# A change to a kernel

A Trainium2 kernel in raw Bass. Each change is traced through the code before it is run; then its result is given, and at the end why.

## The inputs

From the reference program:

~~~python
D_MODEL = 1024
BATCH = 1
SEQ = 512
DEPTH = 2
HEAD_DIM = 64
SCALE = HEAD_DIM ** -0.5
ROPE_THETA = 10000.0
NORM_EPS = 1e-5
BAND = 128
A_HEADS = 8
A_KV_HEADS = 2
A_GROUP = A_HEADS // A_KV_HEADS
CMP_BLOCK = 32
CMP_STRIDE = 16
CMP_HIDDEN = 256
SEL_BLOCK = 64
SEL_TOPK = 16
NSA_WINDOW = 512
NSA_QBLOCK = 64
N_BRANCH = 3
B_HEADS = 8
B_KV_HEADS = 2
B_GROUP = B_HEADS // B_KV_HEADS
B_WINDOW = 128
C_HEADS = 16
C_PATTERNS = ((128, 1), (512, 4), (2048, 16))
A_Q = A_HEADS * HEAD_DIM
A_KV = A_KV_HEADS * HEAD_DIM
A_GATES = A_HEADS * N_BRANCH
B_Q = B_HEADS * HEAD_DIM
B_KV = B_KV_HEADS * HEAD_DIM
EVEN_IN = A_Q + 6 * A_KV + A_GATES + B_Q + 2 * B_KV
EVEN_MIX = A_Q + B_Q
ODD_IN = 3 * C_HEADS * HEAD_DIM
ODD_MIX = C_HEADS * HEAD_DIM
FFN_HIDDEN = -(-8 * D_MODEL // (3 * 256)) * 256
N_EVEN = (DEPTH + 1) // 2
N_ODD = DEPTH // 2
N_EVEN_2 = (DEPTH + 1) // 2
N_ODD_2 = DEPTH // 2
EPS = 1e-6
NEG_INF = -1e30
Q_BLOCK = 128
FOX_WIDTH = D_MODEL // 2
FOX_HEAD_DIM = 64
def setup_inputs(seed=0):
    out = dict(first_inputs(seed))
    for name, value in second_inputs(seed + 1).items():
        if name != "x":
            out[name + "_2"] = value
    return out
def setup_inputs(seed=0):
    import zlib
    import numpy as np
    out = dict(_drawn_inputs(seed))
    spreads = {}
    factors = {'attn_norm': 3.366,
     'cmp_pe_k': 8.0,
     'cmp_pe_v': 5.282,
     'sinks': 5.37,
     'g_mix_post_2': 2.758,
     'g_cross_pre_2': 3.58,
     'g_cross_post_2': 3.038,
     'g_ffn_pre_2': 2.822,
     'g_ffn_post_2': 4.235,
     'c_conv_b_2': 4.156,
     'c_b_a_2': 54.064,
     'c_b_i_2': 23.384}
    for name, (base, spread) in spreads.items():
        noise = np.random.default_rng([zlib.crc32(name.encode()), seed]).standard_normal(out[name].shape)
        drawn = base * np.exp(spread * noise) if base else spread * noise
        out[name] = __import__('jax').numpy.asarray(drawn.astype(out[name].dtype))
    for name, factor in factors.items():
        out[name] = (out[name] * factor).astype(out[name].dtype)
    return out
~~~

## The kernel

This version passes the check below. Parts that the changes do not touch are left out, as marked.

~~~python
from contextlib import ExitStack
import numpy as np
import concourse.bass as bass
from concourse import mybir
P = 128
D = 1024
KT = D // P
T = 512
TB = T // P
MEM = 256
MB = MEM // P
FF = 2816
# ... lines 13 to 18 left out
CW = CT * P
RING = 4
LEAD = RING - 1
CLASSIC = 2
SEGMENTS = {"a": 8, "b": 8, "c": 6}
QUADS = 7
# ... lines 25 to 34 left out
    for part, n in SEGMENTS.items():
# ... lines 36 to 43 left out
V_CHUNKS = {"in_e": 3, "qkv": 8, "ab_in": 4, "xkv0": 8, "xkv1": 8}
CHUNK0, BANK0 = {}, {}
PAIRS, PAIR0 = {}, {}
DONE = []
# ... lines 48 to 61 left out
TILES = {name: m - V_CHUNKS.get(name, 0) for name, m in LINEARS}
PAIRS_AT = {CHUNK0[name]: name for name in PAIRS}
PAIRS_END = {CHUNK0[name] + 2 * n: name for name, n in PAIRS.items()}
def product_done(name, pair, q):
    return DONE[CHUNK0[name]] + QUADS * (pair - 1) + q + 1
# ... lines 67 to 74 left out
CMP_CHUNKS = 8
# ... lines 76 to 82 left out
    at, pieces = v * CW, []
# ... lines 84 to 89 left out
REC = [("u", 4), ("u", 5), ("u", 6), ("l", 0), ("u", 7), ("l", 1), ("g", 0), ("g", 1), ("l", 2), ("l", 3),
# ... lines 91 to 93 left out
REC_BANK = {what: BANK0["rec"] + sum(4 if kind == "l" else 1 for kind, _ in REC[:p]) for p, what in enumerate(REC)}
# ... lines 95 to 108 left out
SUMS = ["in_e", "gu0", "qkv", "gu1", "final", "ab_in", "mem0", "ab_out", "xq0", "xo0", "gu2", "dn2",
        "c_u", "mem1", "c_out", "xq1", "xo1", "gu3", "dn3"]
TOGETHER = {"ab_in": 3, "gu2": 3, "c_u": 3, "gu3": 3, "c_out": 3}
ROWS = ["final", "ab_in", "xo0", "gu2", "dn2", "c_u", "xo1", "gu3", "dn3"]
ADDS = {name: KT - 2 if name in ROWS else KT - 1 for name in SUMS}
# ... lines 114 to 116 left out
    def at(self, n):
        return n if self.i is None else self.i * self.per + (n - self.base)
    def next(self):
        self.n += 1
        return self.at(self.n)
    def enter(self, i, first, per):
        self.i, self.per, self.base, self.before = i, per, first * per, self.n
# ... lines 124 to 129 left out
def two_stacks(nc, x_in, mem_in, weights, small_in, tables_in, rope_in, cmpmask_in, sel_dram, out):
# ... lines 131 to 133 left out
    with ctx:
# ... lines 135 to 140 left out
        w_hi = sb("w_hi", [P, RING, CW], f32r)
        w_lo = sb("w_lo", [P, RING, CW], f32r)
        xl = sb("xl", [P, KT, T], f32r)
        rope = sb("rope", [P, 2, T])
        rstd = sb("rstd", [P, T])
# ... lines 146 to 148 left out
        with nc.sbuf_tensor("gate_t", [P, TB, 24], f32) as gate_t:
# ... lines 150 to 154 left out
        tmpa = sb("tmpa", [P, 2, T])
        tmpb = sb("tmpb", [P, 2, T])
# ... lines 157 to 167 left out
        def place(name, shape, kib, dt=f32):
            if kib == 0:
                with nc.sbuf_tensor(name, shape, dt) as here:
                    return here
            with nc.sbuf_tensor(name + "_below", [P, int(kib * 256)], f32):
                with nc.sbuf_tensor(name, shape, dt) as here:
                    return here
        hh = place("hh", [P, KT, T], 0, f32r)
        hl = place("hl", [P, KT, T], 16, f32r)
        y_dn = place("y_dn", [P, KT, T], 32)
        x_f = place("x_f", [P, 2, T // 2], 32)
        t_f = place("t_f", [P, 2, 4, T // 2], 36)
# ... lines 180 to 186 stand in the diff
        s_c = place("s_c", [P, 2, 8, 32], 4)
        k_r0 = place("k_r0", [P, 3, T], 10)
# ... lines 189 to 223 left out
        y_mid = place("y_mid", [P, KT, T], 48)
# ... lines 225 to 236 left out
        ps = ctx.enter_context(nc.psum_tensor("ps", [P, 8, T], f32))
# ... lines 238 to 241 left out
        hi_ready = sem("hi_ready")
        lo_ready = sem("lo_ready")
        chunk_done = sem("chunk_done")
        evac_done = sem("evac_done")
# ... lines 246 to 262 left out
        silu_ready, prod_ready = sem("silu_ready"), sem("prod_ready")
        hh_ready, hl_ready = sem("hh_ready"), sem("hl_ready")
# ... lines 265 to 274 left out
        quad_lo, quad_lo_sum, sums_ready = sem("quad_lo"), sem("quad_lo_sum"), sem("sums_ready")
        ev_copied, ev_added = sem("ev_copied"), sem("ev_added")
        xg_ready, tf_ready, th_ready, tl_ready = sem("xg_ready"), sem("tf_ready"), sem("th_ready"), sem("tl_ready")
# ... lines 278 to 305 left out
        def step(*segs):
            at = 0
            for i, sg in enumerate(segs):
                nk, sunk = sg["two"][0]["nk"], sg["two"][0]["sink"] is not None
                first = at + (16 * i if sunk else 0)
                sg["at"], sg["weights"] = at, slice(first, first + nk)
                sg["sink_at"] = first - 1 if i else first + nk
                sg["exps"] = slice(first - (sunk and i > 0), first + nk + (sunk and i == 0))
                at += nk
            return list(segs)
        def width(st):
            return st[-1]["at"] + st[-1]["two"][0]["nk"]
        def side_by_side(two):
            places = [(a, *place) for a, u in enumerate(two) for place in u["places"]]
            return [places] if places[0][1] != slice(0, P) else [[place] for place in places]
# ... lines 321 to 328 stand in the diff
        def raw(name, pair, gate, half):
# ... lines 330 to 339 stand in the diff
            with engine.Fori(1, n // 2) as i:
                body(1, i)
                body(2, i)
            body(n - 1, None)
        def pair_at(value, i, per):
            return value if i is None else i * (2 * per) + (value - 2 * per)
# ... lines 346 to 362 left out
        def steps_layer0():
            def pair(branch, t, j):
                first = max(0, t - 1) if branch == "B" else 0
                nk = (t + 1 - first) * P
                which = {"sel": 0, "win": 1, "B": 2}[branch]
                mask = tab[:, T + 2 * P - nk:T + 2 * P] if branch == "B" else tab[:, T - nk:T]
                two = []
                for b, h in enumerate((j, j + 4)):
# ... lines 371 to 374 left out
                    at = 3 * h + which + 1
                    two.append(unit([(q, k)], nk, mask, SCALE, [(rows, j, vals)],
                                    sink=h if branch == "B" else None,
                                    gate=None if branch == "B" else gate_t[:, t, at:at + 1]))
# ... lines 379 to 477 left out
        def _(pool):
# ... lines 479 to 482 left out
            def lows(a, b):
# ... lines 484 to 494 left out
                if whole:
                    before = head // RING - 1
                    with pool.Fori(before, before + whole) as i:
                        for u in range(RING):
                            pool.wait_ge(hi_ready, i * RING + (u + 1 + RING + past))
                            pool.wait_ge(chunk_done, i * RING + (u + 1 + past))
# ... lines 501 to 503 left out
            def sum_up(name):
                first = list(TOGETHER).index(name) * (KT - 1)
                before = sum(ADDS[n] for n in SUMS[:SUMS.index(name)])
                for m in range(1, KT - 1):
                    pool.wait_ge(sq_ready, first + m + 1)
                    if m > 1:
                        pool.wait_ge(acc_ready, before + m - 1)
                    nc.gpsimd.tensor_tensor(acc[:], acc[:], tmpa[:, m % 2], ALU.add).then_inc(acc_ready, 1)
# ... lines 512 to 521 stand in the diff
                            last.then_inc(lo_ready, 2)
                        else:
                            last.then_inc(quad_lo, 1)
                each_pair(pool, name, body)
            def feed_forward_lows(f):
                for part in SEGMENTS:
                    quad_lows(f"pairs{f}{part}")
                    c0 = CHUNK0[f"dn{f}{part}"]
                    lows(c0, c0 + (LEAD if part == "c" else KT))
            pairs_seen = Seq()
            def attention(steps):
                for st in steps:
                    n = pairs_seen.next() - 1
                    pool.wait_ge(wgt_ready, n + 1)
                    for a in range(2):
                        for i, sg in enumerate(st):
# ... lines 538 to 540 left out
                            gate = ones[:, 0:1] if u["gate"] is None else u["gate"]
# ... lines 542 to 570 left out
        def _(pe):
# ... lines 572 to 746 left out
                                    last = nc.tensor.transpose(ps[:, PT_BANKS[a], tokens(sg["at"] // P + kb)],
                                                               pr[:, n % 8, first:first + P], ident[:])
# ... lines 749 to 879 left out
                    last = nc.tensor.matmul(ps[rows, g["bank"], tokens(j)], v_diag[:, a, j, :],
                                            pc_t[:, i % 2, a, :], start=False, stop=True)
                return last
            def first_values():
                c0 = in_e_chunk(TILES["in_e"] - 1) + 1
# ... lines 885 to 911 left out
            def quarter(q, k):
                if q in (0, 1, 5):
                    at = (slice(None), k + (0 if q == 0 else 4), slice(HALF if q == 5 else 0, T if q == 5 else HALF))
# ... lines 915 to 917 left out
            def pair_products(name, combined=None):
                def body(pair, i):
                    banks = dict(zip("abc", pair_banks(name, pair)))
                    g = PAIR0[name] + pair
                    def product_of(q, bank, begins, hook=None):
                        for k in range(4):
# ... lines 924 to 928 left out
                            nc.tensor.matmul(dst, quad(w_hi, name, q)[:, w], hi, start=begins and k == 0, stop=False,
                                             skip_group_check=True)
                            nc.tensor.matmul(dst, quad(w_hi, name, q)[:, w], lo, start=False, stop=False,
                                             skip_group_check=True)
                            last = nc.tensor.matmul(dst, quad(w_lo, name, q)[:, w], hi, start=False, stop=k == 3,
# ... lines 934 to 965 stand in the diff
                def combined(k):
                    pe.wait_ge(tl_ready, 4 * f + k + 1)
                for part, n in SEGMENTS.items():
                    pair_products(f"pairs{f}{part}", combined if part == "a" else None)
                    hl_s.n += n
                    def hidden_ready(k):
                        pe.wait_ge(hl_ready, hl_s.n - n + k + 1)
                    linear(f"dn{f}{part}", n, lambda m, k: (hh[:, k, :], hl[:, k, :]), ready=hidden_ready)
# ... lines 974 to 1095 left out
        def _(act):
            n_ = Shared()
            A = nc.scalar.activation
            act.dma_start(small[:], small_in).then_inc(small_in_sem, 16)
            def raw_in(c, i=None):
                act.wait_ge(w_in[c % RING], chunk_at(16 * (c // RING + 1), i, 16) - (0 if i is None else 16))
            def high_quad(name, pair, q, i=None):
                g, c = PAIR0[name] + pair, CHUNK0[name] + 2 * pair
# ... lines 1104 to 1112 stand in the diff
            def high(c):
                if c >= N_CHUNKS:
                    return
                for k in range(RING):
                    if c - k in PAIRS_AT:
                        for q in (2 * k, 2 * k + 1):
                            if q < QUADS:
                                high_quad(PAIRS_AT[c - k], 0, q)
                        return
                s = c % RING
                raw_in(c)
                if c >= RING:
                    act.wait_ge(chunk_done, slot_free(c))
                A(w_hi[:, s], w_raw[:, s], ACT.Copy).then_inc(hi_ready, 1)
# ... lines 1127 to 1145 left out
            def publish_first(m, gname):
                A(xh[:, m], x[:, m], ACT.Copy, scale=gain(gname, m)).then_inc(xh_ready, 1)
                ins = square_row(x[:, m], m)
# ... lines 1149 to 1153 left out
            def root_rows():
                act.wait_ge(var_done, n_.var.next())
                A(stat[:, 1], stat[:, 1], ACT.Sqrt).then_inc(sd_done, 1)
            def root(n=T):
                act.wait_ge(var_done, n_.var.next())
                A(tmpb[:, 0, 0:n], tmpb[:, 0, 0:n], ACT.Sqrt).then_inc(sd_done, 1)
            def steps(name):
                c0 = CHUNK0[name]
# ... lines 1162 to 1183 left out
            def value_tokens(name, dst, steps):
                c0, n_v = CHUNK0[name] + TILES[name], V_CHUNKS[name]
# ... lines 1186 to 1200 left out
            def attention(steps, hooks, hi=xh, begun=0):
                s0 = n_.pairs.n
                n_.pairs.n += len(steps)
                for s in range(begun, len(steps) + LAG):
                    def copy_turned():
# ... lines 1206 to 1210 left out
                        A(pt[:, n % 4, 0:nk], ps[:, PT_BANKS[1], 0:nk], ACT.Copy).then_inc(pt_copied[1], 1)
# ... lines 1212 to 1222 left out
            def exp_neg_abs(dst, src):
                act.wait_ge(act_in, n_.act_in.next())
# ... lines 1225 to 1231 stand in the diff
                A(t_hi[:, :, k], t_f[:, k % 2], ACT.Copy).then_inc(th_ready, 1)
                if k == 3:
                    n_.tl.n += 4
# ... lines 1235 to 1282 stand in the diff
                        if not last:
                            high_quad(name, pair + 1, q, i)
                        elif q % 2 == 1:
                            high(after + q // 2)
                    copy_part(pair, i, 0, 0, "a")
# ... lines 1288 to 1300 stand in the diff
                        hidden_high(pair, i)
                high_quad(name, 0, QUADS - 1)
                each_pair(act, name, body)
                n_.prod.n += n
            def feed_forward(f, last_part):
                for part in SEGMENTS:
                    pairs(f, part)
# ... lines 1308 to 1311 left out
            def down(f, after):
                for m in range(KT):
                    high(CHUNK0[f"dn{f}c"] + m + LEAD)
                    act.wait_ge(evac_done, BANK0[f"dn{f}c"] + m + 1)
# ... lines 1316 to 1354 left out
            for m in range(TILES["in_e"]):
# ... lines 1356 to 1373 left out
                if 2 <= m < 13:
                    src = q_p0[:, m - 5] if 5 <= m < 9 else rot0[:, m % 2, 0]
# ... lines 1376 to 1392 left out
            def cmp_copy(i):
# ... lines 1394 to 1396 left out
                A(pc_t[:, i % 2], ps[:, MISC, 256:512].rearrange("p (g q) -> p g q", g=2),
                  ACT.Copy).then_inc(cmp_copied, 1)
# ... lines 1399 to 1406 left out
            for t in range(TB):
                if t < TB - 1:
                    act.wait_ge(vtok_ps, n_.vtok.next())
                else:
                    act.wait_ge(chunk_done, DONE[v0 + V_CHUNKS["in_e"] - 1])
                A(v_t0[:, :, t, :], ps[:, 3 + t, 0:V0_COLS].rearrange("p (j c) -> p j c", j=3), ACT.Copy,
                  scale=stat[:, 2, t:t + 1]).then_inc(vtok_copied, 1)
            attention(U0, hooks_at((CMP_EXP, CMP_COPY), lambda i: lambda: cmp_exp(i), lambda i: lambda: cmp_copy(i)),
                      mix_h0, BEGUN0)
            def residual_out(name, gname):
# ... lines 1417 to 1427 stand in the diff
            for m, g in steps("qkv"):
                if m == 0:
                    root()
                    root_rows()
# ... lines 1432 to 1440 left out
            def final_squares():
                for m in range(KT):
# ... lines 1443 to 1445 left out
                    act.wait_ge(evac_done, BANK0["dn1c"] + m + 1)
                    ins = square_row(x[:, m], m)
# ... lines 1448 to 1590 left out
        def _(dve):
# ... lines 1592 to 1636 left out
            def inverse_rms(dst, eps, n=T):
                dve.wait_ge(ss_done, n_.ss.next())
                V.tensor_scalar(tmpb[:, 0, 0:n], ps[:, MISC, 0:n], 1.0 / D, eps, ALU.mult,
                                ALU.add).then_inc(var_done, 1)
                dve.wait_ge(sd_done, n_.sd.next())
                link(V.reciprocal(dst[:, 0:n], tmpb[:, 0, 0:n]))
# ... lines 1643 to 1654 left out
            def inverse_rms_kept(eps):
                inverse_rms_rows(eps)
                link(V.tensor_copy(rstd[:], ps[:, MISC, :]))
# ... lines 1658 to 1661 left out
            def scaled(dst, bank, n=T, r=rstd, rows=P):
                return V.tensor_tensor(dst, bank[0:rows, 0:n], r[0:rows, 0:n], ALU.mult)
# ... lines 1664 to 1686 left out
                V.tensor_tensor(dst, ps[:, g["bank"], :].rearrange("p (f q) -> p f q", f=4),
                                fp(hi)[:, rows, tokens(t)], ALU.subtract).then_inc(mixl_ready, 1)
            def attention(steps, hooks, hi=xh, lo=None):
                s0 = n_.pairs.n
                n_.pairs.n += len(steps)
                for s in range(len(steps) + LAG):
# ... lines 1693 to 1716 left out
                    if 1 <= s <= len(steps):
                        dve.wait_ge(p_ready, 2 * (s0 + s))
                        before, n_segs = (slot - 1) % 4, len(steps[s - 1])
# ... lines 1720 to 1725 left out
            def combine(k, gname):
                n = n_.tl.n + k
                dve.wait_ge(xg_ready, n + 1)
                if k >= 2:
                    dve.wait_ge(tl_ready, n - 1)
                t, lower, upper = t_f[:, k % 2], gain(gname, k), gain(gname, k + 4)
                first, second = slice(0, HALF), slice(HALF, T)
                n1 = mark(V.scalar_tensor_tensor(out=t[:, 0], in0=x[:, k, first], scalar=lower, in1=x_f[:, k % 2],
                                                 op0=ALU.mult, op1=ALU.subtract))
                V.scalar_tensor_tensor(out=t[:, 2], in0=x[:, k + 4, second], scalar=upper, in1=x_f[:, k % 2],
                                       op0=ALU.mult, op1=ALU.subtract)
                dve.wait_ge(dve_self, n1)
                link(V.scalar_tensor_tensor(out=t[:, 1], in0=x[:, k + 4, second], scalar=upper, in1=t[:, 0],
                                            op0=ALU.mult, op1=ALU.add))
                V.scalar_tensor_tensor(out=t[:, 3], in0=x[:, k + 4, first], scalar=upper, in1=t[:, 1],
                                       op0=ALU.mult, op1=ALU.subtract).then_inc(tf_ready, 1)
            def combined_low(k):
                dve.wait_ge(th_ready, n_.tl.n + k + 1)
                V.tensor_tensor(t_lo[:, :, k], t_f[:, k % 2], fp(t_hi)[:, :, k], ALU.subtract).then_inc(tl_ready, 1)
                if k == 3:
                    n_.tl.n += 4
            def sum_weights(name, pair, which, i=None):
                g, c = PAIR0[name] + pair, CHUNK0[name] + 2 * pair
                n = 4 * g
# ... lines 1750 to 1859 stand in the diff
            def down_part(f, part, evac):
                for m in range(KT):
                    dve.wait_ge(chunk_done, DONE[CHUNK0[f"dn{f}{part}"] + m])
                    evac(m, ps[:, (BANK0[f"dn{f}{part}"] + m) % 4, :]).then_inc(evac_done, 1)
                    if m == 4:
                        sums_of_first(f"pairs{f}{chr(ord(part) + 1)}")
            def feed_forward(f, first, more):
# ... lines 1867 to 1871 left out
            def down(f, evac, then):
                for m in range(KT):
                    dve.wait_ge(chunk_done, DONE[CHUNK0[f"dn{f}c"] + m])
                    evac(m, ps[:, (BANK0[f"dn{f}c"] + m) % 4, :]).then_inc(evac_done, 1)
                    if m:
                        then(m - 1)
                then(KT - 1)
            def residual(m, bank):
                return V.tensor_tensor(x[:, m], bank, x[:, m], ALU.add)
            def residual_out(name, gname):
                for m, bank in tiles(name):
# ... lines 1883 to 1894 stand in the diff
            V.tensor_scalar(negsink[:], col("sink", 0, 8), -1.0, None, ALU.mult)
            def decay_rates():
# ... lines 1897 to 1900 left out
                link(V.tensor_tensor(lp[:, 0], lp[:, 0], lp[:, 2], ALU.add))
                V.tensor_scalar(c4[:], lp[:, 0], 4.0, None, ALU.mult)
                link(V.tensor_scalar(c8[:], lp[:, 0], -8.0, None, ALU.mult))
            def first_low(m):
                dve.wait_ge(xh_ready, n_.xh.next())
                V.scalar_tensor_tensor(out=xl[:, m], in0=x[:, m], scalar=gain("attn0", m), in1=fp(xh)[:, m],
                                       op0=ALU.mult, op1=ALU.subtract).then_inc(xl_ready, 1)
# ... lines 1908 to 1910 left out
            for c in range(FIRST_TILES):
                dve.wait_ge(hi_ready, c + 1)
# ... lines 1913 to 2023 left out
            def x_updated(ins):
                ins.then_inc(x_ready, 1)
# ... lines 2026 to 2035 left out
            def add_normed(y, name, m):
                bank = ps[:, NORMED_BANKS[m % 2], :]
                if m >= 2:
                    dve.wait_ge(xl_ready, n_.xl.n)
# ... lines 2040 to 2046 stand in the diff
                    else:
                        dve.wait_ge(last_sq, n_.rows.n + 1)
# ... lines 2049 to 2056 stand in the diff
                for m in range(KT):
                    dve.wait_ge(chunk_done, DONE[CHUNK0[name] + m])
                    added_to(y)(m, ps[:, (BANK0[name] + m) % 4, :]).then_inc(evac_done, 1)
                    if m < KT - 1:
                        publish_square(m)
            def add_normed_rows(y, name, gname=None):
# ... lines 2063 to 2067 left out
                def add(m, n):
# ... lines 2069 to 2098 left out
            def memory_attention(e):
                for m, bank in tiles(f"xkv{e}"):
                    if m == 0:
                        inverse_rms(ps[:, RSTD_BANK, :], 1e-6)
                    scaled(k_x[:, m], bank, MEM, rstd_m).then_inc(evac_done, 1)
# ... lines 2104 to 2106 left out
                    dve.wait_ge(evac_done, BANK0[f"xkv{e}"] + m + 1)
# ... lines 2108 to 2110 left out
                for h in range(2):
                    dve.wait_ge(chunk_done, DONE[CHUNK0[f"xkv{e}"] + TILES[f"xkv{e}"] + 4 * h + 3])
                    for t in range(MB):
                        g = BANK0[f"xkv{e}"] + TILES[f"xkv{e}"] + MB * h + t
                        V.tensor_scalar(v_x[:, t, h * T:(h + 1) * T], ps[:, g % 4, :], stat[:, 2, t:t + 1], None,
                                        ALU.mult).then_inc(evac_done, 1)
                for m, bank in tiles(f"xq{e}"):
                    if m == 0:
                        inverse_rms(rstd, 1e-6)
                    scaled(q_x[:, m], bank).then_inc(evac_done, 1)
# ... lines 2121 to 2127 stand in the diff
                feed_forward(2 + e, copy_out(y_dn), added_to(y_dn))
                sums_out(f"dn{2 + e}c", y_dn)
                inverse_rms_rows(1e-6)
                add_normed_rows(y_dn, f"ffn_post{e}", None if e else "mix_pre1")
            def forget_sums():
                link(V.tensor_scalar(fw[:, 0], fw[:, 0], small[0:8, SMALL["bf"]], None, ALU.add))
# ... lines 2134 to 2141 left out
            for m, bank in tiles("ab_in"):
# ... lines 2143 to 2168 left out
                if kind == "u":
                    link(V.tensor_tensor(gated[:, j, 2:2 + T], gated[:, j, 2:2 + T], tmpb[:, m % 2], ALU.mult))
                    link(V.tensor_scalar(conv_f[:, j], gated[:, j, 2:2 + T], w(2), None, ALU.mult))
                    for a in (1, 0):
                        ins = V.scalar_tensor_tensor(out=conv_f[:, j], in0=gated[:, j, a:a + T], scalar=w(a),
# ... lines 2174 to 2344 left out
    part = lambda n: (512 + 128 * n, 640 + 128 * n)
    pairs = lambda base: [(base + 64 * h, base + 64 * h + 64) for j in range(4) for h in (j, j + 4)]
# ... lines 2347 to 2351 left out
        by_tile, at, parts = _chunks(ff(gate_up)), 0, []
# ... lines 2353 to 2367 left out
    first = np.empty((17 + CMP_CHUNKS, P, CW), np.float32)
    for m in range(TILES["in_e"]):
        first[in_e_chunk(m)] = by_tile[m]
    first[17 + CMP_CHUNKS - V_CHUNKS["in_e"]:] = values.reshape(P, -1, CW).transpose(1, 0, 2)
    for q in range(CMP_CHUNKS):
        first[cmp_chunk(q)] = moving[q]
# ... lines 2374 to 2426 left out
~~~

## The check

Each version is built for the chip and then run in the instruction-level simulator with its race detector on. The run must end, and the outputs must be finite and agree with the reference within bounds. A version can fail by a data race, a semaphore race, a deadlock, NaN or inf, wrong values, a read of memory that it has not written, or a refusal by the build. The simulator fills memory that was never written with NaN and refuses most reads of bytes that still belong to an earlier tile.

## Change 1, to the kernel above

~~~diff
--- before.py
+++ after.py
@@ -180,7 +180,7 @@
         ev = place("ev", [P, 3, T // 2], 48)
         t_hi = place("t_hi", [P, 4, 4, T // 2], 64, f32r)
         t_lo = place("t_lo", [P, 4, 4, T // 2], 80, f32r)
-        w_sum = place("w_sum", [P, 4, T], 96)
+        w_sum = place("w_sum", [P, 2, T], 96)
         z_c = place("z_c", [P, 2, T], 0)
         v_diag = place("v_diag", [P, 2, 4, HD], 0)
         pc_t = place("pc_t", [P, 2, 2, P], 2)
@@ -321,8 +321,9 @@
         def tokens(t):
             return slice(t * P, (t + 1) * P)
         HALF = T // 2
-        EV_FIRST = 8
-        SUM_OF = {2: 0, 3: 1, 4: 2, 5: 3}
+        EV_FIRST = 12
+        SUM_OF = {3: w_sum[:, 0], 4: w_sum[:, 1], 2: ps[:, 4, :], 5: ps[:, 5, :]}
+        ADDED = {"b": 1, "up0": 2, "a": 3, "c": 4, "up1": 5, "gate0": 6}
         def quad(w, name, q):
             first = (q % 2) * T
             return w[:, (CHUNK0[name] + q // 2) % RING, first:first + T]
@@ -330,10 +331,10 @@
             first = half * T
             return w_raw[:, (CHUNK0[name] + 2 * pair + gate) % RING, first:first + T]
         def pair_banks(name, pair):
-            if pair % 2 == 0:
-                return 4, 5, 6
             r = BANK0[name] % RING
-            return tuple((r + 1 + i) % RING for i in range(3))
+            return (r + 3 * (pair % 2)) % RING, (r + 1) % RING, (r + 2) % RING
+        def gate_bank(pair):
+            return ps[:, 6 + pair % 2, :]
         def each_pair(engine, name, body):
             n = PAIRS[name]
             body(0, None)
@@ -512,10 +513,10 @@
             def quad_lows(name):
                 def body(pair, i):
                     for q in range(QUADS):
-                        if q == 5:
+                        if q in (2, 5):
                             continue
                         pool.wait_ge(hi_ready, pair_at(product_done(name, pair, q), i, QUADS))
-                        src = w_sum[:, SUM_OF[q]] if q in SUM_OF else raw(name, pair, q == 6, q != 0)
+                        src = SUM_OF[q] if q in SUM_OF else raw(name, pair, q == 6, q != 0)
                         last = nc.gpsimd.tensor_tensor(quad(w_lo, name, q), src, quad(w_hi, name, q).bitcast(f32),
                                                        ALU.subtract)
                         if q == 6:
@@ -934,32 +935,39 @@
                                                     skip_group_check=True)
                         last.then_inc(chunk_done, 1)
                     def low_ready(q):
-                        n = 5 * g + q + 1
-                        pe.wait_ge(quad_lo, pair_at(n, i, 5))
-                    def added(n):
-                        pe.wait_ge(ev_added, pair_at(n + EV_FIRST, i, 4))
+                        n = 4 * g + {0: 1, 1: 2, 3: 3, 4: 4}[q]
+                        pe.wait_ge(quad_lo, pair_at(n, i, 4))
+                    def low_of_sum_ready(n):
+                        pe.wait_ge(quad_lo_sum, pair_at(2 * g + n, i, 2))
+                    def bank_free(bank):
+                        before = {"a": (2, "gate0"), "b": (1, "up0"), "c": (1, "up1")}[bank]
+                        pe.wait_ge(ev_added, pair_at(6 * (g - before[0]) + ADDED[before[1]] + EV_FIRST, i, 6))
+                        if pair == 0:
+                            pe.wait_ge(evac_done, BANK0[name] - {"a": 3, "b": 2, "c": 1}[bank])
+                        if pair == 1 and bank == "a":
+                            pe.wait_ge(evac_done, BANK0[name])
+                    def copied(n):
+                        pe.wait_ge(ev_copied, pair_at(3 * g + n, i, 3))
                     low_ready(0)
-                    added(4 * (g - 2) + 4)
-                    if pair == 1:
-                        pe.wait_ge(evac_done, BANK0[name])
+                    bank_free("a")
                     product_of(0, "a", True)
                     low_ready(1)
-                    added(4 * (g - 2) + 1)
+                    bank_free("b")
                     product_of(1, "b", True)
-                    low_ready(2)
-                    pe.wait_ge(ev_copied, pair_at(3 * g + 1, i, 3))
+                    low_of_sum_ready(1)
+                    copied(1)
                     product_of(2, "a", False, combined if pair == 0 else None)
                     low_ready(3)
-                    added(4 * (g - 2) + 3)
+                    bank_free("c")
                     product_of(3, "c", True)
                     low_ready(4)
-                    pe.wait_ge(ev_copied, pair_at(3 * g + 2, i, 3))
+                    copied(2)
                     product_of(4, "a", False)
-                    pe.wait_ge(quad_lo_sum, pair_at(g + 1, i, 1))
-                    pe.wait_ge(ev_copied, pair_at(3 * g + 3, i, 3))
+                    low_of_sum_ready(2)
+                    copied(3)
                     product_of(5, "c", False)
                     pe.wait_ge(lo_ready, pair_at(CHUNK0[name] + 2 * pair + 2, i, 2))
-                    added(4 * g + 2)
+                    pe.wait_ge(ev_added, pair_at(6 * g + ADDED["a"] + EV_FIRST, i, 6))
                     product_of(6, "a", False)
                 each_pair(pe, name, body)
             def segments(f):
@@ -1104,9 +1112,9 @@
                 if q in (0, 6):
                     raw_in(c + (q == 6), i)
                 if q in SUM_OF:
-                    n = 4 * g + {3: 1, 4: 2, 2: 3, 5: 4}[q]
+                    n = 4 * g + {3: 1, 4: 2, 2: 4, 5: 4}[q]
                     act.wait_ge(sums_ready, pair_at(n, i, 4))
-                src = w_sum[:, SUM_OF[q]] if q in SUM_OF else raw(name, pair, q == 6, q != 0)
+                src = SUM_OF[q] if q in SUM_OF else raw(name, pair, q == 6, q != 0)
                 free = product_done(name, pair - 1, q) if pair else quad_free(name, q)
                 act.wait_ge(chunk_done, pair_at(free, i, QUADS))
                 A(quad(w_hi, name, q), src, ACT.Copy).then_inc(hi_ready, 1)
@@ -1225,7 +1233,7 @@
                 A(dst, src, ACT.Exp, scale=-1.0).then_inc(act_out, 1)
             def gain_part(k, gname):
                 if k >= 2:
-                    act.wait_ge(tl_ready, n_.tl.n + k - 1)
+                    act.wait_ge(tf_ready, n_.tl.n + k - 1)
                 A(x_f[:, k % 2], x[:, k, HALF:T], ACT.Copy, scale=gain(gname, k)).then_inc(xg_ready, 1)
             def combined_high(k):
                 act.wait_ge(tf_ready, n_.tl.n + k + 1)
@@ -1235,48 +1243,55 @@
             def gate_up(f):
                 name = f"gu{f}"
                 c0, g0 = CHUNK0[name], BANK0[name]
+                gname = f"ffn{f}" if f < 2 else f"ffn_pre{f - 2}"
+                if name not in TOGETHER:
+                    high(c0 + LEAD)
+                combined_high(0)
+                gain_part(2, gname)
+                combined_high(1)
+                gain_part(3, gname)
+                if name in TOGETHER:
+                    root_rows()
+                    high(c0 + LEAD + 1)
+                else:
+                    root()
+                    high(c0 + LEAD + 1)
+                combined_high(2)
+                combined_high(3)
                 for j in range(CLASSIC):
-                    if j == 0 and name in TOGETHER:
-                        combined_high(0)
-                        gain_part(2, f"ffn_pre{f - 2}")
-                        root_rows()
-                        combined_high(1)
-                        gain_part(3, f"ffn_pre{f - 2}")
-                        high(c0 + LEAD + 1)
-                        combined_high(2)
-                        combined_high(3)
-                    elif j == 0:
-                        high(c0 + LEAD)
-                        high(c0 + 1 + LEAD)
-                        root()
-                    else:
+                    if j:
                         high(c0 + 2 * j + LEAD)
                         high(c0 + 2 * j + 1 + LEAD)
-                    act.wait_ge(evac_done, g0 + 2 * j + 2)
-                    A(tmpa[:, j % 2], tmpa[:, j % 2], ACT.Silu).then_inc(silu_ready, 1)
-                    act.wait_ge(prod_ready, n_.prod.next())
-                    A(hh[:, j, :], tmpb[:, j % 2], ACT.Copy).then_inc(hh_ready, 1)
+                    if j < CLASSIC - 1:
+                        classic_silu(f, j)
+                        classic_high(j)
+            def classic_silu(f, j):
+                act.wait_ge(evac_done, BANK0[f"gu{f}"] + 2 * j + 2)
+                A(tmpa[:, j % 2], tmpa[:, j % 2], ACT.Silu).then_inc(silu_ready, 1)
+            def classic_high(j):
+                act.wait_ge(prod_ready, n_.prod.next())
+                A(hh[:, j, :], tmpb[:, j % 2], ACT.Copy).then_inc(hh_ready, 1)
             def pairs(f, part):
                 name, after = f"pairs{f}{part}", CHUNK0[f"dn{f}{part}"]
                 n, j0 = PAIRS[name], CLASSIC if part == "a" else 0
-                done0 = n_.prod.n
+                done0 = n_.prod.n + (part == "a")
                 def copy_part(pair, i, which, q, bank):
                     g = PAIR0[name] + pair
                     act.wait_ge(chunk_done, pair_at(product_done(name, pair, q), i, QUADS))
-                    used = 4 * (g - 1) + (1, 3, 2)[which]
-                    act.wait_ge(ev_added, pair_at(used + EV_FIRST, i, 4))
+                    used = 6 * (g - 1) + ADDED["bca"[which]]
+                    act.wait_ge(ev_added, pair_at(used + EV_FIRST, i, 6))
                     A(ev[:, which], ps[:, pair_banks(name, pair)["abc".index(bank)], 0:HALF],
                       ACT.Copy).then_inc(ev_copied, 1)
                 def silu(pair, i):
                     g = PAIR0[name] + pair
-                    act.wait_ge(ev_added, pair_at(4 * g + 4 + EV_FIRST, i, 4))
-                    A(tmpa[:, pair % 2], tmpa[:, pair % 2], ACT.Silu).then_inc(silu_ready, 1)
+                    act.wait_ge(ev_added, pair_at(6 * g + ADDED["gate0"] + EV_FIRST, i, 6))
+                    A(gate_bank(pair), gate_bank(pair), ACT.Silu).then_inc(silu_ready, 1)
                 def hidden_high(pair, i):
                     act.wait_ge(prod_ready, pair_at(done0 + pair + 1, i, 1))
                     j = j0 + pair
                     dst = hh[:, j, :] if i is None else \
                         hh[:, bass.ds(i * 2 + (j - 2), 1), :].rearrange("p a t -> p (a t)")
-                    A(dst, tmpb[:, pair % 2], ACT.Copy).then_inc(hh_ready, 1)
+                    A(dst, gate_bank(pair), ACT.Copy).then_inc(hh_ready, 1)
                 def body(pair, i):
                     last = pair == n - 1
                     def ahead(q):
@@ -1288,13 +1303,18 @@
                     ahead(0)
                     if pair:
                         silu(pair - 1, i)
+                    elif part == "a":
+                        classic_silu(f, CLASSIC - 1)
                     ahead(1)
                     copy_part(pair, i, 1, 2, "a")
                     ahead(2)
+                    copy_part(pair, i, 2, 3, "c")
+                    ahead(3)
                     if pair:
                         hidden_high(pair - 1, i)
-                    copy_part(pair, i, 2, 3, "c")
-                    for q in range(3, QUADS):
+                    elif part == "a":
+                        classic_high(CLASSIC - 1)
+                    for q in range(4, QUADS):
                         ahead(q)
                     if last:
                         silu(pair, i)
@@ -1417,11 +1437,8 @@
                 for m, g in steps(name):
                     act.wait_ge(evac_done, g + 1)
                     publish(m, gname)
-                    if m >= 4:
-                        gain_part(m - 4, gname)
-                    if m >= 5:
-                        combined_high(m - 5)
-                combined_high(3)
+                gain_part(0, gname)
+                gain_part(1, gname)
             residual_out("out_e", "ffn0")
             gate_up(0)
             feed_forward(0, lambda: down(0, lambda m: publish(m, "attn1")))
@@ -1750,110 +1767,132 @@
                 if which == 3:
                     for a in (c, c + 1):
                         dve.wait_ge(w_in[a % RING], chunk_at(16 * (a // RING + 1), i, 16) - (0 if i is None else 16))
-                if g and which != 5:
-                    dve.wait_ge(quad_lo, pair_at(5 * (g - 1) + which + 1, i, 5))
+                if g and which in (3, 4):
+                    dve.wait_ge(quad_lo, pair_at(4 * (g - 1) + which, i, 4))
                 if which in (2, 5):
                     dve.wait_ge(sums_ready, pair_at(n + (1 if which == 2 else 3), i, 4))
-                dst = w_sum[:, SUM_OF[which]]
+                dst = SUM_OF[which]
                 if which == 3:
                     ins = V.scalar_tensor_tensor(out=dst, in0=raw(name, pair, 1, 0), scalar=-1.0,
                                                  in1=raw(name, pair, 1, 1), op0=ALU.mult, op1=ALU.subtract)
                 elif which == 4:
                     ins = V.tensor_tensor(dst, raw(name, pair, 0, 0), raw(name, pair, 1, 0), ALU.subtract)
                 elif which == 2:
-                    ins = V.scalar_tensor_tensor(out=dst, in0=w_sum[:, SUM_OF[3]], scalar=-1.0,
+                    ins = V.scalar_tensor_tensor(out=dst, in0=SUM_OF[3], scalar=-1.0,
                                                  in1=raw(name, pair, 0, 0), op0=ALU.mult, op1=ALU.subtract)
                 else:
-                    ins = V.tensor_tensor(dst, raw(name, pair, 0, 1), w_sum[:, SUM_OF[2]], ALU.subtract)
+                    ins = V.tensor_tensor(dst, raw(name, pair, 0, 1), SUM_OF[2], ALU.subtract)
                 ins.then_inc(sums_ready, 1)
-            def sums_of_first(name):
-                for which in (3, 4, 2, 5):
-                    sum_weights(name, 0, which)
-            def low_of_sum(name, pair, i=None):
-                dve.wait_ge(hi_ready, pair_at(product_done(name, pair, 5), i, QUADS))
-                V.tensor_tensor(quad(w_lo, name, 5), w_sum[:, SUM_OF[5]], quad(w_hi, name, 5).bitcast(f32),
+            def sums_of_first(name, which=(3, 4, 2, 5)):
+                for q in which:
+                    sum_weights(name, 0, q)
+            def low_of_sum(name, pair, q, i=None):
+                dve.wait_ge(hi_ready, pair_at(product_done(name, pair, q), i, QUADS))
+                V.tensor_tensor(quad(w_lo, name, q), SUM_OF[q], quad(w_hi, name, q).bitcast(f32),
                                 ALU.subtract).then_inc(quad_lo_sum, 1)
             def gate_up(f):
-                name = f"gu{f}"
+                name, first = f"gu{f}", f"pairs{f}a"
                 c0, g0 = CHUNK0[name], BANK0[name]
-                for j in range(CLASSIC):
-                    for q, dst in ((0, tmpb), (1, tmpa)):
-                        m = 2 * j + q
-                        if m == 0 and f >= 2:
-                            gname = f"ffn_pre{f - 2}"
-                            combine(0, gname)
-                            combined_low(0)
-                            inverse_rms_kept(1e-6)
-                            for k in range(1, 4):
-                                combine(k, gname)
-                                combined_low(k)
-                        dve.wait_ge(chunk_done, DONE[c0 + m])
-                        if m == 0 and f < 2:
-                            inverse_rms(rstd, 1e-5)
-                        scaled(dst[:, j % 2], ps[:, (g0 + m) % 4, :]).then_inc(evac_done, 1)
-                    if j == 0 and f < 2:
-                        sums_of_first(f"pairs{f}a")
-                    dve.wait_ge(silu_ready, n_.silu.next())
-                    V.tensor_tensor(tmpb[:, j % 2], tmpa[:, j % 2], tmpb[:, j % 2],
-                                    ALU.mult).then_inc(prod_ready, 1)
-                    dve.wait_ge(hh_ready, n_.hh.next())
-                    V.tensor_tensor(hl[:, j, :], tmpb[:, j % 2], fp(hh)[:, j, :], ALU.subtract).then_inc(hl_ready, 1)
+                gname = f"ffn{f}" if f < 2 else f"ffn_pre{f - 2}"
+                def evict(m):
+                    dve.wait_ge(chunk_done, DONE[c0 + m])
+                    scaled((tmpa if m % 2 else tmpb)[:, m // 2], ps[:, (g0 + m) % 4, :]).then_inc(evac_done, 1)
+                combine(0, gname)
+                combine(1, gname)
+                combined_low(0)
+                if f < 2:
+                    inverse_rms(rstd, 1e-5)
+                else:
+                    inverse_rms_kept(1e-6)
+                combine(2, gname)
+                combined_low(1)
+                sums_of_first(first, (3, 4))
+                evict(0)
+                evict(1)
+                combine(3, gname)
+                combined_low(2)
+                sums_of_first(first, (2, 5))
+                combined_low(3)
+                classic_product(0)
+                low_of_sum(first, 0, 2)
+                classic_low(0)
+                evict(2)
+                evict(3)
+                low_of_sum(first, 0, 5)
+            def classic_product(j):
+                dve.wait_ge(silu_ready, n_.silu.next())
+                V.tensor_tensor(tmpb[:, j % 2], tmpa[:, j % 2], tmpb[:, j % 2], ALU.mult).then_inc(prod_ready, 1)
+            def classic_low(j):
+                dve.wait_ge(hh_ready, n_.hh.next())
+                V.tensor_tensor(hl[:, j, :], tmpb[:, j % 2], fp(hh)[:, j, :], ALU.subtract).then_inc(hl_ready, 1)
             def pairs(f, part):
                 name = f"pairs{f}{part}"
                 n, j0 = PAIRS[name], CLASSIC if part == "a" else 0
-                silus, hidden = n_.silu.n, n_.hh.n
+                silus, hidden = n_.silu.n + (part == "a"), n_.hh.n + (part == "a")
                 first, second = slice(0, HALF), slice(HALF, T)
                 def hidden_product(pair, i):
                     dve.wait_ge(silu_ready, pair_at(silus + pair + 1, i, 1))
-                    V.tensor_tensor(tmpb[:, pair % 2], tmpa[:, pair % 2], tmpb[:, pair % 2],
+                    V.tensor_tensor(gate_bank(pair), gate_bank(pair), tmpb[:, pair % 2],
                                     ALU.mult).then_inc(prod_ready, 1)
                 def hidden_low(pair, i):
                     dve.wait_ge(hh_ready, pair_at(hidden + pair + 1, i, 1))
                     j = j0 + pair
                     at = (lambda t: t[:, j, :]) if i is None else \
                         (lambda t: t[:, bass.ds(i * 2 + (j - 2), 1), :].rearrange("p a t -> p (a t)"))
-                    V.tensor_tensor(at(hl), tmpb[:, pair % 2], at(fp(hh)), ALU.subtract).then_inc(hl_ready, 1)
+                    V.tensor_tensor(at(hl), gate_bank(pair), at(fp(hh)), ALU.subtract).then_inc(hl_ready, 1)
                 def body(pair, i):
                     last, g = pair == n - 1, PAIR0[name] + pair
                     a, b, c = (ps[:, bank, 0:HALF] for bank in pair_banks(name, pair))
-                    up, gate = tmpb[:, pair % 2], tmpa[:, pair % 2]
+                    up, gate = tmpb[:, pair % 2], gate_bank(pair)
                     def done(q):
                         dve.wait_ge(chunk_done, pair_at(product_done(name, pair, q), i, QUADS))
                     def ahead(which):
                         if not last:
                             sum_weights(name, pair + 1, which, i)
+                    def low_ahead(q):
+                        if not last:
+                            low_of_sum(name, pair + 1, q, i)
                     def copied(which):
                         dve.wait_ge(ev_copied, pair_at(3 * g + which + 1, i, 3))
-                    def added(ins):
-                        ins.then_inc(ev_added, 1)
+                    def added(what):
+                        dve.wait_ge(ev_added, pair_at(6 * g + ADDED[what] + EV_FIRST, i, 6))
                     ahead(3)
                     ahead(4)
                     done(1)
                     copied(0)
-                    added(V.tensor_tensor(up[:, first], b, ev[:, 0], ALU.add))
+                    V.tensor_tensor(b, b, ev[:, 0], ALU.add).then_inc(ev_added, 1)
                     ahead(2)
+                    added("b")
+                    V.tensor_tensor(up[:, first], b, rstd[:, first], ALU.mult).then_inc(ev_added, 1)
                     ahead(5)
                     if pair:
                         hidden_product(pair - 1, i)
-                        hidden_low(pair - 1, i)
+                    elif part == "a":
+                        classic_product(CLASSIC - 1)
                     done(4)
                     copied(2)
-                    added(V.tensor_tensor(gate[:, second], a, ev[:, 2], ALU.add))
+                    V.tensor_tensor(gate[:, second], a, ev[:, 2], ALU.add).then_inc(ev_added, 1)
+                    low_ahead(2)
+                    if pair:
+                        hidden_low(pair - 1, i)
+                    elif part == "a":
+                        classic_low(CLASSIC - 1)
                     done(5)
                     copied(1)
-                    added(V.tensor_tensor(up[:, second], c, ev[:, 1], ALU.add))
-                    dve.wait_ge(ev_added, pair_at(4 * g + 2 + EV_FIRST, i, 4))
+                    V.tensor_tensor(c, c, ev[:, 1], ALU.add).then_inc(ev_added, 1)
+                    added("a")
                     V.tensor_tensor(gate[:, second], gate[:, second], rstd[:, second], ALU.mult)
-                    dve.wait_ge(ev_added, pair_at(4 * g + 3 + EV_FIRST, i, 4))
-                    V.tensor_tensor(up, up, rstd[:], ALU.mult)
+                    added("c")
+                    V.tensor_tensor(up[:, second], c, rstd[:, second], ALU.mult).then_inc(ev_added, 1)
                     done(6)
-                    added(V.tensor_tensor(gate[:, first], a, rstd[:, first], ALU.mult))
-                    if not last:
-                        low_of_sum(name, pair + 1, i)
-                    else:
+                    V.tensor_tensor(gate[:, first], a, rstd[:, first], ALU.mult).then_inc(ev_added, 1)
+                    low_ahead(5)
+                    if last:
                         hidden_product(pair, i)
                         hidden_low(pair, i)
-                low_of_sum(name, 0)
+                if part != "a":
+                    low_of_sum(name, 0, 2)
+                    low_of_sum(name, 0, 5)
                 each_pair(dve, name, body)
                 n_.silu.n += n
                 n_.hh.n += n
@@ -1883,12 +1922,7 @@
                     residual(m, bank).then_inc(evac_done, 1)
                     if m:
                         publish(m - 1, gname)
-                    if m >= 5:
-                        combine(m - 5, gname)
-                        combined_low(m - 5)
                 publish(KT - 1, gname)
-                combine(3, gname)
-                combined_low(3)
             dve.wait_ge(small_in_sem, 16)
             V.memset(stat[:], 1.0).then_inc(rows_set, 1)
             V.engine_nop().then_inc(ev_added, EV_FIRST)
@@ -2040,7 +2074,7 @@
                 link(V.tensor_tensor(bank, y[:, m], ps[:, RSTD_BANK, :], ALU.mult))
                 x_updated(V.scalar_tensor_tensor(out=bank, in0=bank, scalar=gain(name, m),
                                                  in1=x[:, m], op0=ALU.mult, op1=ALU.add))
-            def copies_out(name, y, then=None):
+            def copies_out(name, y):
                 for m in range(KT):
                     if m < KT - 1:
                         dve.wait_ge(chunk_done, DONE[CHUNK0[name] + m])
@@ -2049,8 +2083,6 @@
                     V.tensor_copy(y[:, m], ps[:, (BANK0[name] + m) % 4, :]).then_inc(evac_done, 1)
                     if m < KT - 1:
                         publish_square(m)
-                    if m == KT - 2:
-                        sums_of_first(then)
             def added_to(y):
                 return lambda m, bank: V.tensor_tensor(y[:, m], bank, y[:, m], ALU.add)
             def sums_out(name, y):
@@ -2121,7 +2153,7 @@
                     dve.wait_ge(evac_done, BANK0[f"xq{e}"] + m + 1)
                     V.engine_nop().then_inc(proj_ready, 1)
                 attention(UX, {})
-                copies_out(f"xo{e}", y_mid, f"pairs{2 + e}a")
+                copies_out(f"xo{e}", y_mid)
                 inverse_rms_rows(1e-6)
                 add_normed_rows(y_mid, f"cross_post{e}", f"ffn_pre{e}")
                 gate_up(2 + e)
~~~

### Trace

1. Hunks in order.
- `w_sum` shrinks to two SBUF tiles; `SUM_OF[2]`, `SUM_OF[5]` become PSUM banks 4 and 5.
- `EV_FIRST` 12 and `ADDED` numbering six `ev_added` steps per pair; `pair_banks` stays within banks 0–3; `gate_bank` is bank 6 or 7.
- Pool skips q 2 and 5: four lows plus `lo_ready`.
- PE: new `low_ready`, `low_of_sum_ready`, `bank_free`, `copied`.
- ACT: q2 waits for sum 4; `gain_part` waits `tf_ready`; `gate_up` and `pairs` reordered, classic tile 1 moved into pair 0 of part "a"; `residual_out` keeps only two gain parts.
- DVE: sums, two lows per pair, `gate_up`, `pairs`, `residual_out`, `copies_out`.

2. PSUM operand legality. `b, b, ev[:, 0]` has one PSUM input. So do `gate_bank(pair)` with `tmpb`, `gate_bank` with `hh`, raw with `SUM_OF[2]`, and `SUM_OF[q]` with `w_hi`. The Trainium skill's PSUM page allows VectorE one PSUM tensor input and requires 4-byte writes; all are fp32. Pool cannot touch PSUM: its sources are raw for 0, 1, 6 and `w_sum` for 3, 4, since `if q in (2, 5): continue`. Legal.

3. Does `ev_added` counting match? DVE increments in `body`: b (1), up[:first] (2), gate second from a (3), c (4), up[:second] (5), gate first (6). This equals `ADDED`. For g=0, `bank_free("a")` waits 6·(−2)+6+12=6, already given by `engine_nop().then_inc(ev_added, EV_FIRST)`. At g=3, a waits 6·1+6+12=24, the end of pair 1, which used the same bank. `pair_at` uses per=6 throughout. For ev slots, `"bca"[which]` gives ev0→b, ev1→c, ev2→a, matching the DVE reads.

4. Product banks. With r=BANK0%4, even pairs use r, r+1, r+2 and odd ones r+3, r+1, r+2. At pair 0, bank r last held tile BANK0−4, freed at evac BANK0−3; b at BANK0−2; c at BANK0−1; pair 1's a at BANK0. All are waited. Later, b waits up0 of g−1 and c waits up1 of g−1, the last DVE reads there. PE's q6 adds into a only after `ADDED["a"]`. DVE writes b in place, but PE's next write there is q1 with begins=True. The down product after the last odd pair starts in bank r, whose last reader was pair n−2, and its later k steps wait `hl_ready` of the last hidden tile before the other banks are reached.

5. Can sum banks 4 and 5 collide or be overwritten? DVE sum 5 reads bank 4, so an ACT read of bank 4 at that moment would collide under the Trainium skill's bank rule. ACT's q2 now waits count 4, after sum 5. `low_of_sum(2)` waits `hi_ready` of q2, so ACT is finished with bank 4. The rewrite by `ahead(2)` for pair+1 follows `low_of_sum` of the current pair on DVE: in `gate_up` or before `each_pair` for pair 0, in the previous body otherwise. Bank 5 is the same with `low_ahead(5)`.

6. `w_sum` reuse: `which in (3, 4)` waits `4*(g-1)+which`. Pool's per-pair order 0,1,3,4 puts q3 third and q4 fourth, so 4(g−1)+3 and +4 are exact; Pool itself waited for ACT. PE's map {0:1,1:2,3:3,4:4} receives q 0, 1, 3 and the argument 4; `low_ready(2)` is gone. `quad_lo_sum` gets 2 then 5, matching 2g+1 and 2g+2.

7. Gate banks. Pair p writes bank 6+p%2; the previous user p−2 ended with `hidden_low(p-2)` in body(p−1), which waited `hh_ready`. Meanwhile ACT works on the other bank for p−1. `silu` waits count 6; `hidden_product` waits `silu_ready`; `hidden_high` waits `prod_ready`; `hidden_low` waits `hh_ready`. In the loop, bodies 1 and 2 keep the parity of the real pair. Bank 7 may be MISC, whose number is left out; the statistics are read into `rstd` in `gate_up` before any gate write, and later sums follow dn evacuation.

8. Does `gate_up` lock up? DVE: combine 0, combine 1, low 0, rms, combine 2, low 1, sums 3/4, evict 0/1, combine 3, low 2, sums 2/5, low 3. ACT: high 0, gain 2 (tf≥1), high 1, gain 3 (tf≥2), root, `high(c0+4)`, high 2, high 3. Gains 0 and 1 precede it: printed for `residual_out`; for f≥2 the printed old `gate_up` also issued only gains 2 and 3, the earlier ones being in omitted lines. Combine 2 needs tl≥1 (low 0), combine 3 needs tl≥2 (low 1). rms needs root, reached after tf=2. `x_f` reuse on `tf_ready` is enough because only the combine reads it.

9. Then ACT does silu 0 (evac g0+2) and classic_high 0, then `high(c0+5)` = q2, q3 and `high(c0+6)` = q4, q5. q2 needs sum 4, already issued by DVE before `classic_product(0)`. DVE's low of q2 follows, then classic_low 0, evicts 2 and 3, low of q5. Chunks c0+1 and c0+2 freeing those slots do not need that DVE work. No cycle.

10. Pair 0 of part "a". ACT: copy q0, ahead 0, classic_silu 1 (evac g0+4), ahead 1, copy q2, ahead 2, copy q3, ahead 3, classic_high 1. DVE: aheads, b, up0, ahead 5, classic_product 1, a, low_ahead 2, classic_low 1. Ahead 2 needs DVE's ahead 5, which precedes every DVE wait on that ACT step. PE's q4 needs only copy q3. The middle body is the same with pair−1 in the classic's place; the last ends with silu, product, high, low. Counts: `silus` adds one, `classic_product(1)` takes the missing number, and pair 0 expects base+3; prod and hh agree. `hl_ready` arrives classic 0, classic 1, pair 0, as `hl_s` expects.

11. Buffers: `tmpb[:, 1]` of classic 1 ends before pair 1 writes it, since `classic_low(1)` waited ACT. `tmpb[:, 0]` is released by `classic_low(0)` before pair 0. `x_f` and `t_f` at 32–44 KiB are clear of `hh`/`hl` (0–32); `y_dn` overlays them only after combining. Moving `combine` (f<2) and the first sums (f≥2) later delays their reads as well as their writes; `x` is next written in the down part. `copies_out` loses its `then`, and its printed caller drops the argument.

12. For later parts, DVE makes the first sums at dn tile 4, while ACT needs q2 at about dn tile 6 by `high`'s mapping (the loop is partly omitted). `low_of_sum(name, 0, 2)` and `(…, 5)` then run before `each_pair`.

13. Weighing: no printed line breaks. The riskiest access is ACT's q2 read of bank 4 beside DVE's sum 5, closed by `2: 4` in the `sums_ready` table. What remains is omitted bank constants and loader waits. The forecast is a pass.

Verdict before the run: it passes the check (chance of passing: 80 in 100).

### Result

The version passed the check. It also gave the right result on a Trainium2 chip.

## Why change 1 passed

A near version failed with a data race:

~~~text
PsumBankConflict: PSUM bank conflict (core 0): Activation READ(ps) and the earlier DVE READ(ps) both use PSUM bank 4, partitions 0-31, and nothing orders them: the earlier instruction is DVE instruction #487 and engine Activation is only synchronized with DVE instructions through #485.
Prior Instruction I-22083 : DVE TensorTensor wait:S[sums_ready]>=7 out=[dt.float32@ps_set+2560:[[4096, 128], [1, 512]]] in=[dt.float32@w_raw_set+3584:[[4096, 128], [1, 512]], dt.float32@ps_set+2048:[[4096, 128], [1, 512]]] op=AluOpType.subtract  update:S[sums_ready]++1
[cut]
~~~

From that version to this one:

~~~diff
--- before.py
+++ after.py
@@ -1113,5 +1113,5 @@
                     raw_in(c + (q == 6), i)
                 if q in SUM_OF:
-                    n = 4 * g + {3: 1, 4: 2, 2: 3, 5: 4}[q]
+                    n = 4 * g + {3: 1, 4: 2, 2: 4, 5: 4}[q]
                     act.wait_ge(sums_ready, pair_at(n, i, 4))
                 src = SUM_OF[q] if q in SUM_OF else raw(name, pair, q == 6, q != 0)
~~~

Moving the q2 and q5 sums into PSUM (`2: ps[:, 4, :], 5: ps[:, 5, :]`) gives bank 4 two readers. DVE computes sum 5 as `raw(name, pair, 0, 1)` minus `SUM_OF[2]`, and ACT copies `SUM_OF[2]` into `w_hi` for q2. The rule comes from the PSUM skill page and the message: two engines may not touch one bank and quadrant at once, reads included.

The sums are counted in the order 3, 4, 2, 5, so q2's own sum is number 3 of each pair and sum 5 is number 4. ACT's wait uses `2: 4`, which holds the copy until sum 5 has finished reading bank 4.

The near version differs only there, with `2: 3`. Its message shows the DVE subtract waiting `sums_ready` >= 7, with input at `ps_set+2048` (2048/512 = bank 4) and output at 2560 (bank 5). That is sum 5 with g = 1, since 4·1 + 3 = 7. ACT's wait was also 4·1 + 3 = 7, so it ordered ACT after sum 2 only; the message puts ACT synchronized through #485 while #487 was open. The cut message does not print the ACT instruction, but the only line that differs sets the sums wait of ACT's copies, and only q2's entry changes, so the ACT read of bank 4 is the q2 copy. With `2: 4` the wait is 8, which only sum 5 supplies.

The trace in hindsight. The forecast was right, and step 5 decided it: it names the same pair of bank 4 readers and the count 4 that orders them. Step 10 is false in "PE's q4 needs only copy q3". Before q4 the code runs `low_ready(4)` and `copied(2)`, a wait for 3g+2, and the second copy of a pair is `copy_part(pair, i, 1, 2, "a")`, the copy of q2; copy q3 is number 3 and gates q5. Its no-deadlock result still stands.

The end of step 4 (the bank in which down starts), step 7 on MISC, step 8 on gains 0 and 1 for f≥2, and step 12 rested on left-out lines. The passing run settles these for the simulator, and the correct chip result agrees.

To carry over. When a buffer read by two engines moves from SBUF to PSUM, list every reader of that bank and check that each wait covers the other engine's last read, not just the write that produced the data.
